# A change to a kernel

A Trainium2 kernel in raw Bass. Each change is traced through the code before it is run; then its result is given, and at the end why.

## The inputs

From the reference program:

~~~python
D_MODEL = 2048
BATCH = 1
SEQ = 256
DEPTH = 1
DN_HEADS = 16
DN_DK = 128
DN_DV = 128
DN_CONV = 4
DN_CHUNK = 64
DN_QK = DN_HEADS * DN_DK
DN_V = DN_HEADS * DN_DV
DA_HEADS = 16
DA_HEAD_DIM = 64
DA_V_DIM = 2 * DA_HEAD_DIM
DA_QK = DA_HEADS * 2 * DA_HEAD_DIM
DA_V = DA_HEADS * DA_V_DIM
Q_BLOCK = 128
D_FF = -(-8 * D_MODEL // (3 * 256)) * 256
DEEPNORM_ALPHA = (2 * DEPTH) ** 0.25
DEEPNORM_BETA = (8 * DEPTH) ** -0.25
LN_EPS = 1e-5
RMS_EPS = 1e-6
IN_SIZES = (DN_QK, DN_QK, DN_V, DN_V, DN_HEADS, DN_HEADS, DA_QK, DA_QK, DA_V, D_MODEL, D_MODEL)
D_IN = sum(IN_SIZES)
kernel_name = 'hybrid_gdn_diffattn_alibi_deepnorm'
_drawn_inputs = setup_inputs
def setup_inputs(seed: int = 0) -> dict:
    key = jax.random.key(seed)
    ks = jax.random.split(key, 16)
    f32 = jnp.float32
    bounds = _partition_bounds()
    def dense(k, shape, fan_in, gain=1.0):
        return jax.random.normal(k, shape, f32) * (gain * fan_in ** -0.5)
    col_scale = np.ones((D_IN,), np.float32)
    col_scale[bounds[2]:bounds[3]] = DEEPNORM_BETA
    col_scale[bounds[8]:bounds[9]] = DEEPNORM_BETA
    x = jax.random.normal(ks[0], (BATCH, SEQ, D_MODEL), f32)
    w_in = dense(ks[1], (DEPTH, D_MODEL, D_IN), D_MODEL) * jnp.asarray(col_scale)
    conv_w = dense(ks[2], (DEPTH, DN_CONV, 2 * DN_QK + DN_V), DN_CONV)
    a_log = jnp.log(jax.random.uniform(ks[3], (DEPTH, DN_HEADS), f32, 1.0, 16.0))
    dt = jnp.exp(jax.random.uniform(ks[4], (DEPTH, DN_HEADS), f32, math.log(1e-3), math.log(1e-1)))
    dt_bias = dt + jnp.log(-jnp.expm1(-dt))
    dn_norm_w = 1.0 + 0.02 * jax.random.normal(ks[5], (DEPTH, DN_DV), f32)
    da_lambda = 0.1 * jax.random.normal(ks[6], (DEPTH, 4, DA_HEAD_DIM), f32)
    da_norm_w = 1.0 + 0.02 * jax.random.normal(ks[7], (DEPTH, DA_V_DIM), f32)
    w_branch_a = dense(ks[8], (DEPTH, DN_V, D_MODEL), DN_V, DEEPNORM_BETA)
    w_branch_b = dense(ks[9], (DEPTH, DA_V, D_MODEL), DA_V, DEEPNORM_BETA)
    w_out = dense(ks[10], (DEPTH, D_MODEL, D_MODEL), D_MODEL, DEEPNORM_BETA)
    ln_g = 1.0 + 0.02 * jax.random.normal(ks[11], (DEPTH, 2, D_MODEL), f32)
    ln_b = 0.02 * jax.random.normal(ks[12], (DEPTH, 2, D_MODEL), f32)
    w_gate = dense(ks[13], (DEPTH, D_MODEL, D_FF), D_MODEL, DEEPNORM_BETA)
    w_up = dense(ks[14], (DEPTH, D_MODEL, D_FF), D_MODEL, DEEPNORM_BETA)
    w_down = dense(ks[15], (DEPTH, D_FF, D_MODEL), D_FF, DEEPNORM_BETA)
    return {'x': x, 'w_in': w_in, 'conv_w': conv_w, 'a_log': a_log, 'dt_bias': dt_bias,
            'dn_norm_w': dn_norm_w, 'da_lambda': da_lambda, 'da_norm_w': da_norm_w,
            'w_branch_a': w_branch_a, 'w_branch_b': w_branch_b, 'w_out': w_out,
            'ln_g': ln_g, 'ln_b': ln_b, 'w_gate': w_gate, 'w_up': w_up, 'w_down': w_down}
def setup_inputs(seed=0):
    import zlib
    import numpy as np
    out = dict(_drawn_inputs(seed))
    spreads = {}
    factors = {'a_log': 3.048, 'dn_norm_w': 8.0, 'da_lambda': 3.354, 'da_norm_w': 8.0}
    for name, (base, spread) in spreads.items():
        noise = np.random.default_rng([zlib.crc32(name.encode()), seed]).standard_normal(out[name].shape)
        drawn = base * np.exp(spread * noise) if base else spread * noise
        out[name] = __import__('jax').numpy.asarray(drawn.astype(out[name].dtype))
    for name, factor in factors.items():
        out[name] = (out[name] * factor).astype(out[name].dtype)
    return out
~~~

## The kernel

This version passes the check below. Parts that the changes do not touch are left out, as marked.

~~~python
import math
from contextlib import ExitStack
import numpy as np
import concourse.bass as bass
from concourse import mybir
F32 = mybir.dt.float32
I32 = mybir.dt.int32
F32R = mybir.dt.float32r
ALU = mybir.AluOpType
ACT = mybir.ActivationFunctionType
X = mybir.AxisListType.X
P = 128
D = 2048
SEQ = 256
TOK = SEQ // P
KC = D // P
HEADS = 16
HB = 4
NB = HEADS // HB
CH = 64
# ... lines 21 to 23 left out
NG = 512
# ... lines 25 to 29 left out
HEAD_SLOTS = [0, 5, 10, 15]
# ... lines 31 to 70 left out
for _n, _w in [("ident", P), ("after", P), ("same", P), ("upto", CH), ("eye", CH), ("incl", CH),
               ("pairs", CH), ("level", LEVELS * CH), ("negdist", 3 * P), ("slopes", HEADS)]:
# ... lines 73 to 86 left out
def build(nc, xT, xrow, weights, w_ab, consts, early, params, lam_in, ln_in, out):
    ctx = ExitStack()
    def sb(name, shape, dt=F32):
        return ctx.enter_context(nc.sbuf_tensor(name, shape, dt))
    def sem(name):
        return ctx.enter_context(nc.semaphore(name))
    with ctx:
        act_x = sb("act_x", [P, 2, KC, SEQ], F32R)
        act_a = sb("act_a", [P, 2, KC, SEQ], F32R)
        dn = ExitStack()
        def tmp(name, shape):
            return dn.enter_context(nc.sbuf_tensor(name, shape, F32))
        cT = tmp("cT", [P, 3, HB, SEQ])
# ... lines 100 to 103 left out
        T = tmp("T", [P, 8, CH])
        Pm = tmp("Pm", [P, 8, CH])
# ... lines 106 to 112 left out
        S = tmp("S", [P, HB, P])
# ... lines 114 to 117 left out
        act_b = sb("act_b", [P, 2, KC, SEQ], F32R)
# ... lines 119 to 131 left out
        sm = sb("sm", [P, 72])
# ... lines 133 to 140 left out
        qT = sb("qT", [P, HB, SEQ])
        kT = sb("kT", [P, HB, SEQ])
        vda = sb("vda", [P, TOK, NG])
        soft = sb("soft", [P, 9 * P])
        pr = soft[:, 0:6 * P].rearrange("p (m n) -> p m n", m=2)
        pT = soft[:, 6 * P:9 * P]
# ... lines 147 to 149 left out
        turned = soft[:, 0:4 * SEQ].rearrange("p (c s) -> p c s", c=4)
# ... lines 151 to 155 left out
        B = [ctx.enter_context(nc.psum_tensor(f"B{i}", [P, NG], F32)) for i in range(4)]
        def c(name):
            a, b = CONST[name]
            return cst[:, a:b]
# ... lines 160 to 163 left out
        B4 = [b[:, :].rearrange("p (h d) -> p h d", h=HB) for b in B]
        B8 = [b[:, :].rearrange("p (h d) -> p h d", h=8) for b in B]
        C8 = [b[:, 0:8 * SB].rearrange("p (h d) -> p h d", h=8) for b in B]
        TT, WT = Pm[:, :, 0:SB], Pm[:, :, SB:CH]
# ... lines 168 to 178 left out
        def conv_in(kind, h):
            if kind:
                return rawT[:, h, :]
            return B[h // 2][:, h % 2 * SEQ:(h % 2 + 1) * SEQ]
        def bc(ap, n):
            return ap.unsqueeze(2).broadcast_to([P, ap.shape[1], n])
        def rep(ap, m):
            return ap.unsqueeze(1).broadcast_to([P, m, ap.shape[1]])
# ... lines 187 to 196 left out
        xres = [b[:, :, :].rearrange("p h s -> p (h s)").rearrange("p (t n) -> p t n", t=TOK) for b in (qT, kT)]
        w_first = flat(AT[:, :, :])[:, 0:NG].rearrange("p (k c) -> p k c", c=2 * HEADS)
        w_ab2 = act_a[:, 0, 0:4, :].rearrange("p a b -> p (a b)").rearrange("p (k c) -> p k c", c=4 * HEADS)
        warm = flat(TTf[:, :, :])
        centre, sums = (flat(QKT[:, :, :])[:, i * P:(i + 1) * P] for i in range(2))
        vtok = flat(kT[:, :, :]).rearrange("p (a q x) -> p a q x", a=4, x=SB)
        turn_v, turn_o, turn_c = (nc.dram_tensor(n, (4, SB, 4, 8 * SB), F32).ap() for n in ("turn_v", "turn_o", "turn_c"))
        moved = flat(qT[:, :, :]).rearrange("p (a q i) -> p a q i", a=4, i=SB)
        rawT = flat(vda[:, :, :]).rearrange("p (h s) -> p h s", h=HB)
        turn_q, turn_w = (nc.dram_tensor(n, (4, SB, 4, 8 * SB), F32).ap() for n in ("turn_q", "turn_w"))
# ... lines 207 to 212 stand in the diff
            return (flat(hraw[:, :, :]) if last_four(jj) else gate_b(1))[:, a * P:b * P]
        def p_rows(jj):
            return p_at(jj, 0, 3)
        def p_spare(jj):
            return p_at(jj, 3, 5)
        def p_land(jj):
            return p_at(jj, 5, 8).rearrange("p (a m i) -> p a m i", a=4, i=SB)
        def o_rows(jj):
            return flat(hraw[:, :, :]) if last_four(jj) else gate_b(0)
        def o_land(jj):
            return landed(qT) if last_four(jj) else gate_b(2).rearrange("p (a q x) -> p a q x", a=4, x=SB)
# ... lines 224 to 226 left out
        xf = [b[:, t, :].rearrange("p (q s) -> p q s", q=4) for b in (hraw, vda) for t in range(TOK)]
# ... lines 228 to 266 left out
        counted = """pe_conv dve_raw dve_conv act_silu dve_cw act_tap
# ... lines 268 to 270 left out
            dve_oh dve_oS pe_oT act_oT dve_oT
            dve_qkT pe_s dve_s1 dve_mx act_exp dve_pd dve_pT pe_pv act_oss dve_oh2 dve_qkS dve_wS
            act_oT2 dve_oT2 dve_m pe_mT dve_turn act_mT dve_mT dve_qs pool_rs dve_ss pool_rinv dve_os pool_os pool_chain conv_chain build_chain scan_chain da_chain gain_chain""".split()
        N = {n: sem(n) for n in once + counted}
# ... lines 275 to 291 left out
        def hi(buf, k, n, t0=0, t1=SEQ):
            return buf[:, 0, bass.ds(k, n), t0:t1]
        def lo(buf, k, n, t0=0, t1=SEQ):
# ... lines 295 to 317 left out
        def _(sp):
# ... lines 319 to 344 left out
            sp.dma_start(vda[:, 0, 0:4 * CH], lam_in).then_inc(const_full, 16)
# ... lines 346 to 352 left out
            for i in range(6):
# ... lines 354 to 356 left out
                if 1 <= i < 5:
                    a = slice((i - 1) * NG, i * NG)
# ... lines 359 to 375 left out
        def _(pe):
            def mm(o, l, r, start=True, stop=True):
                return nc.tensor.matmul(o, l, r, start=start, stop=stop)
            def early_tile(n):
                piece = [i for i, (a, b) in enumerate(XP) if a <= TK * n < b][0]
                for f in range(2):
                    pe.wait_ge((x_hi, x_lo)[f], piece + 1)
                    for k in range(TK):
                        if f == 0:
                            pe.wait_ge(first_hi if n < HALVED and k == 0 else hi_done, n + 1)
                        for t in range(TOK):
                            mm(pg[0][t][:, :], act_x[:, f, TK * n + k, t * P:(t + 1) * P], whi[:, n, k, :],
                               n == f == k == 0, False)
                for k in range(TK):
                    pe.wait_ge(first_lo if n < HALVED and k == 0 else lo_done, n + 1)
                    for t in range(TOK):
                        last = mm(pg[0][t][:, :], act_x[:, 0, TK * n + k, t * P:(t + 1) * P], wlo[:, n, k, :], False, False)
                return last
            def gemm_tile(n, q, a, k0, pair, last):
# ... lines 395 to 400 left out
                for k in range(TK):
                    for t in range(TOK):
# ... lines 403 to 405 left out
                        mm(pg[pair][t][:, :], xh, whi[:, r, k, :], first, False)
                        mm(pg[pair][t][:, :], xh, wlo[:, r, k, :], False, False)
                        end = mm(pg[pair][t][:, :], xl, whi[:, r, k, :], False, last and k == TK - 1)
                end.then_inc(tile_used, 1)
            def half_tile(m, at, x, k0, pair, t, first, last):
                pe.wait_ge(hi_done, m + 1)
                pe.wait_ge(lo_done, m + 1)
                for k in range(TK):
                    xh = x[:, 0, k0 + k, t * P:(t + 1) * P]
                    xl = x[:, 1, k0 + k, t * P:(t + 1) * P]
                    mm(pg[pair][t][:, :], xh, at[0][:, k, :], first and k == 0, False)
                    mm(pg[pair][t][:, :], xh, at[1][:, k, :], False, False)
                    end = mm(pg[pair][t][:, :], xl, at[0][:, k, :], False, last and k == TK - 1)
                return end
            def prologue(s):
                if s in (3, 4):
# ... lines 422 to 424 left out
                    for k in range(8 * (s - 3), 8 * (s - 2)):
# ... lines 426 to 428 left out
                        for f in range(2):
                            last = mm(B[0][0:4 * HEADS, 0:SEQ], w_ab2[:, k, :], act_x[:, f, k, :],
# ... lines 431 to 433 left out
                if s == 5:
# ... lines 435 to 437 left out
                    for t in range(TOK):
                        last = mm(B[1][:, 32 * t:32 * t + 32], oh[0:4 * HEADS, t, :], pz[0:4 * HEADS, 3, :])
                    last.then_inc(N["pe_abT"], 1)
                if s == 8:
                    pe.wait_ge(N["dve_pro"], 1)
                    mm(B[3][:, 0:32], c("same"), g_all[:, :])
                    mm(B[3][:, 32:64], c("after"), g_all[:, :])
                    mm(B[3][:, 64:96], centre, g_all[:, :]).then_inc(N["pe_sc0"], 1)
                if s == 9:
                    pe.wait_ge(N["act_gc"], 1)
                    nc.tensor.transpose(B[3][0:SB, P:2 * P], pz[:, 1, :], ident).then_inc(N["pe_gT"], 1)
# ... lines 449 to 470 left out
            def sub(q):
                return slice(q * SB, (q + 1) * SB)
            def dn_build(j, s):
# ... lines 474 to 481 left out
                if s == 14:
                    pe.wait_ge(N["act_sqk"], 1 + 2 * j + 2)
                    pe.wait_ge(N["dve_ktail"], 1 + j + 1)
                    for t in range(TOK):
                        for h in range(HB):
                            kc = cT[:, 0, h, t * P:(t + 1) * P]
                            last = mm(B4[2 + t][:, h, :], kc, kc)
                    last.then_inc(N["pe_kk"], 1)
                if s in GROW:
                    k = GROW[s]
                    f0, f1 = SB if k == 0 else 0, SB if k == GROWN - 1 else CH
                    pe.wait_ge(N["dve_x"], 1 + GROWN * j + k + 1)
                    waits_end()
                    for i in range(8):
                        for q in range(4):
                            a = sub(q)
                            last = mm(B8[1][a, i, f0:f1], (Tc if k == 0 else Pc)[a, i, :], Pm[a, i, f0:f1])
                    last.then_inc(N["pe_x"], 1)
                if s == OFF_P:
                    pe.wait_ge(N["dve_t"], 1 + 2 * j + 1)
                    waits_end()
                    for i in range(8):
                        for q in (0, 2):
                            last = mm(C8[2][sub(q + 1), i, :], AT[sub(q), i, sub(q + 1)], Tc[sub(q), i, :])
                    last.then_inc(N["pe_p"], 1)
                if s == OFF_T:
                    pe.wait_ge(N["dve_p"], 1 + j + 1)
                    waits_end()
                    for i in range(8):
                        for q in (0, 2):
                            b = sub(q + 1)
                            last = mm(C8[1][sub(q), i, :], Pc[b, i, :], TT[b, i, :])
                    last.then_inc(N["pe_t"], 1)
                if s == OFF_64:
# ... lines 516 to 518 left out
                    for i in range(HB):
                        mm(B8[1][CH:P, i, :], AT[0:CH, i, CH:P], T[0:CH, i, :])
                        last = mm(B8[1][0:CH, HB + i, :], AT[0:CH, HB + i, CH:P], T[0:CH, HB + i, :])
                    last.then_inc(N["pe_p21"], 1)
                if s == OFF_64 + 1:
                    pe.wait_ge(N["act_p21"], 1 + j + 1)
                    waits_end()
                    for i in range(HB):
                        mm(B8[2][0:CH, i, :], Pm[CH:P, i, :], TTf[CH:P, i, CH:P])
                        last = mm(B8[1][0:CH, i, :], Pm[0:CH, HB + i, :], Pm[0:CH, i, :])
                    last.then_inc(N["pe_x21"], 1)
            def dn_scan(j, s, alone=False):
                if s == 0:
                    pe.wait_ge(N["act_silu"], 1 + 3 * j + 3)
                    for t in range(TOK):
                        for h in range(HB):
                            last = mm(B4[3 * t][:, h, :], cT[:, 0, h, t * P:(t + 1) * P], cT[:, 2, h, t * P:(t + 1) * P])
                        last.then_inc(N["pe_kq"], 1)
                s -= SCAN
                if s == 0:
                    pe.wait_ge(N["act_x21"], 1 + j + 1)
                    pe.wait_ge(N["dve_v"], 1 + 2 * j + 1)
                    for h in range(HB):
                        last = mm(B4[1][:, h, :], TTf[:, h, :], vr[:, 0, h, :])
                    last.then_inc(N["pe_z"], 1)
                if s == 1:
                    pe.wait_ge(N["dve_vn"], 1 + 2 * j + 1)
                    pe.wait_ge(N["dve_qk"], 1 + 2 * j + 2)
                    for h in range(HB):
                        last = mm(B4[2][:, h, :], ktail[:, h, :], vn[:, 0, h, :])
                    last.then_inc(N["pe_so"], 1)
                    for h in range(HB):
                        last = mm(B4[3][:, h, :], QKT[:, h, :], vn[:, 0, h, :])
                    last.then_inc(N["pe_so"], 1)
                if s == 2:
                    pe.wait_ge(N["act_s"], 1 + j + 1)
                    for h in range(HB):
                        mm(B4[1][:, h, :], cT[:, 0, h, P:SEQ], S[:, h, :])
                        last = mm(B4[0][:, h, :], cT[:, 2, h, P:SEQ], S[:, h, :])
                    last.then_inc(N["pe_ks"], 1)
                if s == 3:
                    pe.wait_ge(N["dve_r"], 1 + j + 1)
                    for h in range(HB):
                        last = mm(B4[2][:, h, :], TTf[:, HB + h, :], vr[:, 1, h, :])
                    last.then_inc(N["pe_z"], 1)
                if s == 4:
                    pe.wait_ge(N["dve_vn"], 1 + 2 * j + 2)
                    pe.wait_ge(N["act_o0"], 1 + j + 1)
                    for h in range(HB):
                        last = mm(B4[3][:, h, :], QKT[:, HB + h, :], vn[:, 1, h, :])
                    last.then_inc(N["pe_o1"], 1)
                    for t in range(TOK):
                        for h in range(HB):
                            last = nc.tensor.transpose(B4[t][:, h, :], cT[:, 2, h, t * P:(t + 1) * P], ident)
                    last.then_inc(N["pe_qtok"], 1)
                if alone and s in OT_SLOTS:
                    t = OT_SLOTS.index(s)
                    pe.wait_ge(N["dve_oh"], 1 + 2 * j + t + 1)
                    for h in range(HB):
                        last = nc.tensor.transpose(B4[2 + t][:, h, :], od[:, t, h, :], ident)
                    last.then_inc(N["pe_oT"], 1)
            def da_mix(j, s):
# ... lines 581 to 605 stand in the diff
                for t in range(TOK):
                    for i in range(4):
                        last = nc.tensor.transpose(B4[t][:, i, :], hraw[:, t, i * P:(i + 1) * P], ident)
                last.then_inc(N["pe_mT"], 1)
            def body(n, g, a, mixes=(), before=None):
                for i in range(4):
                    pair = i % 2
                    pe.wait_ge(evac[pair], g + i // 2)
# ... lines 614 to 621 left out
            for i in range(WARM):
                mm(B[3][:, :], warm[:, 0:P], warm[:, 0:NG])
# ... lines 624 to 712 left out
        def _(act):
# ... lines 714 to 743 left out
            def prologue(s):
# ... lines 745 to 748 left out
                if s == 5:
                    act.wait_ge(N["pe_ab"], 1)
                    copy(oh[0:4 * HEADS, :, :], B[0][0:4 * HEADS, 0:SEQ].rearrange("p (t d) -> p t d", t=TOK)
# ... lines 752 to 755 left out
                    nc.scalar.activation(pz[:, 3, 0:HEADS], par[:, slice(*PARAM["alog"])], ACT.Exp
                                         ).then_inc(N["act_pro"], 1)
                    for t in range(TOK):
                        last = nc.scalar.activation(scal[:, :, 4 * t:4 * t + 4],
                                                    B[1][:, 32 * t:32 * t + HEADS].rearrange("p (j h) -> p j h", h=HB),
# ... lines 761 to 765 left out
                if s == 9:
                    act.wait_ge(N["pe_sc0"], 1)
                    for t in range(TOK):
                        for f, at in (("eg", 0), ("tail", 32)):
                            a0 = SC[f][0] + 4 * t
                            last = nc.scalar.activation(scal[:, :, a0:a0 + 4],
                                                        B[3][:, at + HEADS * t:at + HEADS * t + HEADS]
                                                        .rearrange("p (j h) -> p j h", h=HB), ACT.Exp)
                    last.then_inc(N["act_tot"], 1)
                    for t in range(TOK):
                        by_t = B[3][:, 64 + HEADS * t:64 + HEADS * (t + 1)].rearrange("p (j h) -> p j h", h=HB)
# ... lines 777 to 781 left out
                    copy(sums[0:SB, :], B[3][0:SB, P:2 * P]).then_inc(N["act_gT"], 1)
# ... lines 783 to 817 left out
            def dn_conv(j, s):
                for kind, slots in enumerate(CONV_SLOTS):
# ... lines 820 to 849 left out
            def dn_build(j, s):
# ... lines 851 to 858 left out
                if s == 13:
                    act.wait_ge(N["pe_ktok"], 1 + j + 1)
                    act.wait_ge(N["dve_oh"], 1 + 2 * j)
                    for t in range(TOK):
                        for h in range(HB):
                            i = HB * t + h
                            last = nc.scalar.activation(QKT[:, i, :], B4[3 - 2 * t][:, h, :], ACT.Square,
# ... lines 866 to 871 left out
                if s == OFF_COPY:
                    act.wait_ge(N["dve_t"], 1 + 2 * j + 1)
                    for q in range(4):
                        a = slice(q * SB, (q + 1) * SB)
                        copy(TTf[a, :, a], TT[a])
                    for q in range(2):
                        a = slice(q * SB, (q + 1) * SB)
                        last = copy(T[a, :, a], Tc[a])
                    last.then_inc(N["act_tt"], 1)
                if s == OFF_64:
                    act.wait_ge(N["dve_t"], 1 + 2 * (j + 1))
                    act.wait_ge(N["act_tt"], 1 + j + 1)
                    copy(Pm[0:CH, 0:HB, :], TTf[CH:P, HB:8, CH:P])
                    act.wait_ge(N["pe_p21"], 1 + j + 1)
                    copy(Pm[CH:P, 0:HB, :], B8[1][CH:P, 0:HB, :])
                    copy(Pm[0:CH, HB:8, :], B8[1][0:CH, HB:8, :]).then_inc(N["act_p21"], 1)
                if s == OFF_64 + 1:
                    act.wait_ge(N["pe_x21"], 1 + j + 1)
                    copy(TTf[0:CH, 0:HB, CH:P], B8[2][0:CH, 0:HB, :], -1.0)
                    copy(TTf[0:CH, HB:8, CH:P], B8[1][0:CH, 0:HB, :], -1.0).then_inc(N["act_x21"], 1)
# ... lines 892 to 909 left out
            def dn_scan(j, s, alone=False):
# ... lines 911 to 920 left out
                if s == 5:
                    act.wait_ge(N["dve_o1"], 1 + j + 1)
                    nc.scalar.activation(QKT[:, :, :], od8, ACT.Square).then_inc(N["act_osq"], 1)
                    act.wait_ge(N["pe_qtok"], 1 + j + 1)
                    for t in range(TOK):
                        last = nc.scalar.activation(AT[:, 4 * t:4 * t + 4, :], B4[t], ACT.Square)
# ... lines 927 to 946 left out
            def da_evac(n, i, j, first):
                act.wait_ge(tile_used, n)
                what = ("q", "k", "v", "g")[i] if first else ("g", "q", "k", "v")[i]
                if first and what == "q":
                    act.wait_ge(c_kept, 32 * NB)
                    rows_out(i % 2, lambda t: hraw[:, t, :], scale=CH ** -0.5)
                if first and what == "k":
                    act.wait_ge(N["dve_qkT"], 1 + 1)
                    rows_out(i % 2, lambda t: hraw[:, t, :])
                if not first and what in "qk":
                    which = "qk".index(what)
                    act.wait_ge(N["dve_qkT"], 1 + 2)
# ... lines 959 to 961 left out
                    for t in range(TOK):
                        last = nc.scalar.activation(by_channel[:, t], pg[i % 2][t][:, :].rearrange("p (h b i) -> p h b i", h=HB, b=4),
                                                    ACT.Copy, scale=CH ** -0.5 if what == "q" else 1.0)
# ... lines 965 to 969 left out
                if what == "v":
                    act.wait_ge(N["pe_pv"], 1 + HB * j)
                    rows_out(i % 2, lambda t: vda[:, t, :])
                if what == "g":
                    act.wait_ge(N["dve_oT"], 1 + 2 * NB)
                    rows_out(i % 2, lambda t: gates[:, 0, t, bass.ds(NG * j, NG)])
            def da_mix(j, s):
                for h, s0 in enumerate(HEAD_SLOTS):
                    if s == s0 + 1:
                        act.wait_ge(N["dve_mx"], 1 + HB * j + h + 1)
                        for r, (a, b) in enumerate([(0, P), (P, 3 * P)]):
                            for m in range(2):
                                i = 2 * r + m
                                last = nc.scalar.activation(pr[:, m, a:b], pr[:, m, a:b], ACT.Exp,
                                                            bias=sm[:, 28 + i:29 + i], accum_out=sm[:, 32 + i:33 + i])
                        last.then_inc(N["act_exp"], 1)
                for h, s0 in enumerate(HEAD_SLOTS):
                    if s == PV_SLOTS[h]:
# ... lines 988 to 994 stand in the diff
                for b in range(4):
                    act.dma_start(dst[b * SB:(b + 1) * SB], scratch[:, :, b].rearrange("a x (q i) -> x a q i", i=SB)
                                  ).then_inc(full, 16)
            def qk_back(j, s):
                if s in DA_BACK:
                    which = DA_BACK.index(s)
                    act.wait_ge(q_kept, 16 * (2 * j + which - 1))
                    if which or not isinstance(j, int):
                        act.wait_ge(N["dve_qkS"], 2 * j + which - 1)
# ... lines 1004 to 1009 left out
            def oa_read(b):
                act.wait_ge(w_kept, 16 * (b + 1))
                if isinstance(b, int) and b == NB - 1:
                    act.wait_ge(N["pe_s"], 1 + HEADS)
# ... lines 1014 to 1034 left out
            def gb_evac(n, i):
                act.wait_ge(tile_used, n)
                if i == 0:
                    act.wait_ge(w_kept, 16 * (NB - 1))
                    act.wait_ge(N["dve_qkS"], 1 + 2 * (NB - 1))
# ... lines 1040 to 1076 left out
            def normalize(i, t, cq):
                act.wait_ge(N["act_var"], TOK * i + t + 1)
                yv = y[:, t, cq * NG:(cq + 1) * NG]
                nc.scalar.activation(yv, yv, ACT.Identity, bias=sm[:, 60 + t:61 + t], scale=sm[:, 58 + t:59 + t]
# ... lines 1081 to 1134 left out
            def up(n, g, cnt, place, cq=None):
                first = isinstance(n, int) and n == N_FFN
                for s in range(TPG - 1 if first else 0, 2 * TPG):
# ... lines 1138 to 1141 left out
                    if s == TPG - 1:
# ... lines 1143 to 1146 left out
                        for t in range(TOK):
                            last = nc.scalar.activation(vda[:, t, :], pg[0][t][:, :], ACT.Silu)
                        last.then_inc(evac[0], 1)
            def down(piece, n, g, tiles, buf, cnt, place):
                for s in range(4 * tiles):
# ... lines 1152 to 1159 left out
                    if piece == 2 and s == 3 * tiles:
                        nc.scalar.activation(sm[:, 66:67], sm[:, 56:57], ACT.Sqrt)
            ffn_walk(act, up, down)
            for t in range(TOK):
                act.wait_ge(N["dve_var"], t + 1)
                nc.scalar.activation(sm[:, 58 + t:59 + t], sm[:, 56 + t:57 + t], ACT.Sqrt).then_inc(N["act_root"], 1)
        @block.gpsimd
        def _(pool):
# ... lines 1168 to 1207 left out
            def os_root(i):
                pool.wait_ge(N["dve_os"], 1 + i + 1)
                root(sm[:, 48:50], sm[:, 42:44]).then_inc(N["pool_os"], 1)
# ... lines 1211 to 1224 left out
        def _(dve):
            V = nc.vector
            def tt(o, a, b, op):
                return V.tensor_tensor(o, a, b, op)
# ... lines 1229 to 1232 left out
            def stt(o, a, s, b, op0, op1):
                return V.scalar_tensor_tensor(out=o, in0=a, scalar=s, in1=b, op0=op0, op1=op1)
# ... lines 1235 to 1268 left out
            def prologue(s):
# ... lines 1270 to 1288 left out
                if s == 4:
# ... lines 1290 to 1296 left out
                    V.tensor_reduce(lam[:, :], vda[:, 1, 0:2 * CH].rearrange("p (a d) -> p a d", a=2), X, ALU.add
                                    ).then_inc(N["dve_lam"], 1)
                if s == 5:
                    dve.wait_ge(const_full, 48)
                    dve.wait_ge(N["pe_abT"], 1)
                    for t in range(TOK):
                        pro(tt(pz[:, 0, t * HEADS:(t + 1) * HEADS], B[1][:, 32 * t + HEADS:32 * t + 2 * HEADS], par[:, slice(*PARAM["dt"])],
                               ALU.add))
                    stt(pz[:, 1, :], pz[:, 0, :], -1.0, pz[:, 0, :], ALU.mult, ALU.max).then_inc(N["dve_sc0"], 1)
# ... lines 1306 to 1312 left out
                    for k in range(7, 0, -1):
                        pro(stt(e, e, 2.0 / (2 * k + 1), r2, ALU.add, ALU.mult))
                    pro(stt(e, e, 2.0, r, ALU.add, ALU.mult))
                    pro(stt(e, pz[:, 0, :], 0.0, e, ALU.max, ALU.add))
                    for t in range(TOK):
                        a = slice(t * HEADS, (t + 1) * HEADS)
                        pro(stt(g_all[:, a], e[:, a], -1.0, pz[:, 3, 0:HEADS], ALU.mult, ALU.mult))
                    dve.wait_ge(N["act_lam"], 1)
                    ts(lam[:, 0:1], lam[:, 0:1], lam[:, 1:2], ALU.subtract, LAMBDA_INIT, ALU.add).then_inc(N["dve_pro"], 1)
                if s == 6:
                    dve.wait_ge(N["act_beta"], 1)
                    beta = scal[:, :, slice(*SC["beta"])]
# ... lines 1325 to 1331 left out
            def g_next(j):
                dve.wait_ge(N["act_decay"], 1 + j)
                V.tensor_copy(gcur[:, :].unsqueeze(1), scal[:, bass.ds(j, 1), NCUR:NCUR + 8]).then_inc(N["dve_g"], 1)
            def dn_conv(j, s):
                if s == 4:
                    dve.wait_ge(N["act_tap"], 1 + 6 * j)
                    a0 = PARAM["conv"][0]
                    V.tensor_copy(cw[:, :, :, :].rearrange("p k h c -> p (k h c)").unsqueeze(1),
# ... lines 1340 to 1346 left out
                for kind, slots in enumerate(CONV_SLOTS):
# ... lines 1348 to 1352 left out
                    for back in range(1, CONV):
                        for i in range(2):
                            h = 2 * half + i
                            w = cw[:, kind, h, CONV - 1 - back:CONV - back]
                            dst = cT[:, kind, h, back:SEQ]
                            ins = stt(dst, conv_in(kind, h)[:, 0:SEQ - back], w, dst, ALU.mult, ALU.add)
# ... lines 1359 to 1362 left out
            def v_scaled(j, t):
                tt(vr[:, t].rearrange("p h (a x) -> p h a x", x=SB), by_source(vtok).rearrange("p (h t) a x -> p h t a x", t=TOK)[:, :, t],
                   d_("rinv")[:, HB * t:HB * (t + 1)].unsqueeze(2).unsqueeze(3).broadcast_to([P, HB, 4, SB]), ALU.mult
                   ).then_inc(N["dve_v"], 1)
            def dn_build(j, s, ch):
                if s == 12:
                    ch(V.tensor_copy(cur[:, :].unsqueeze(1), scal[:, bass.ds(j, 1), 0:NCUR]))
                if s == 1 and not isinstance(j, int):
                    g_next(j)
                if s == 13:
                    dve.wait_ge(N["act_sqk"], 1 + 2 * j + 1)
                    tt(ktail[:, :, :], B4[3], bc(s_("tail")[:, 0:HB], P), ALU.mult).then_inc(N["dve_ktail"], 1)
# ... lines 1375 to 1379 left out
                if s == 14:
                    dve.wait_ge(N["act_decay"], 1 + j + 1)
                    dve.wait_ge(N["pe_x21"], 1 + j)
                    ch(tt(AT[:, :, :], decm[:, :, :], bc(d_("e"), P), ALU.mult))
                if s == 15:
# ... lines 1385 to 1389 left out
                    for q in range(4):
                        a = slice(q * SB, (q + 1) * SB)
                        last = tt(WT[a], AT[a, :, a], rep(masks[:, 1, :], 8)[a], ALU.mult)
                    ch(last)
                if s == 16:
                    ch(V.transpose(Tc[:, :, :], rows_apart(WT)))
                    ch(tt(blocks_apart(Pc), blocks_apart(Tc), sel.unsqueeze(1).unsqueeze(3).broadcast_to([P, EB, SB // EB, EB]), ALU.mult))
                    V.tensor_reduce(a8, Pc[:, :, :].rearrange("p g (b x) -> p g x b", x=EB), X, ALU.add)
                    V.tensor_copy(t8, eye8.rearrange("p (r c) -> p r c", c=EB)).then_inc(N["dve_a8"], 1)
                if s == 19:
                    dve.wait_ge(N["pool_t8"], 1 + j + 1)
                    ch(tt(blocks_apart(Pc), t8.unsqueeze(2).broadcast_to([P, EB, SB // EB, EB]),
                          sel.unsqueeze(1).unsqueeze(3).broadcast_to([P, EB, SB // EB, EB]), ALU.mult))
                    ch(V.transpose(rows_apart(TT), Pc[:, :, :]))
                    V.transpose(Tc[:, :, :], TT).then_inc(N["dve_x"], 1)
                if s in GROW:
# ... lines 1406 to 1410 left out
                    else:
                        if k == 0:
                            ch(V.tensor_copy(WT, B8[1][:, :, SB:CH]))
# ... lines 1414 to 1416 left out
                        tt(Pc[:, :, :], Tc[:, :, :], rep(masks[:, k + 4, :], 8), ALU.mult).then_inc(N["dve_x"], 1)
                if s in MASK:
                    i = MASK.index(s)
                    ch(tt(decm[:, 4 * i:4 * i + 4, :], decm[:, 4 * i:4 * i + 4, :], rep(c("same"), 4), ALU.mult))
# ... lines 1421 to 1423 left out
                if s == OFF_T:
                    dve.wait_ge(N["pe_t"], 1 + j + 1)
                    for q in (0, 2):
                        a, b = (slice((q + o) * SB, (q + o + 1) * SB) for o in range(2))
                        ins = ts(TTf[a, :, b], C8[1][a], -1.0, ALU.mult)
                    ch(ins)
                    V.transpose(T[SB:CH, :, 0:SB], TTf[0:SB, :, SB:CH]).then_inc(N["dve_t"], 1)
# ... lines 1431 to 1439 left out
            def dn_scan(j, s, ch, alone=False):
# ... lines 1441 to 1450 left out
                if s == O_SCALED:
                    dve.wait_ge(N["pool_rs"], 1 + j + 1)
                    for t in range(TOK):
                        tt(od[:, t], od[:, t], bc(d_("rs")[:, HB * t:HB * (t + 1)], P), ALU.mult
# ... lines 1455 to 1462 left out
                if not alone and s in O_LO:
                    t = O_LO.index(s)
                    dve.wait_ge(N["act_oT"], 1 + 2 * j + 2)
                    tt(half_of(by_block(lo(act_a, HB * j, HB)), t), half_of(by_source(oT), t),
                       half_of(by_block(hi(act_a, HB * j, HB)), t), ALU.subtract).then_inc(N["dve_oT"], 1)
                s -= SCAN
                if s in (0, 3):
                    t = s // 3
                    dve.wait_ge(N["pe_z"], 1 + 2 * j + t + 1)
                    tt(vn[:, t], B4[1 + t], bc(d_("e")[:, HB * t:HB * (t + 1)], P), ALU.mult).then_inc(N["dve_vn"], 1)
                if s == 2:
                    dve.wait_ge(N["pe_ks"], 1 + j + 1)
                    eg = bc(s_("eg")[:, HB:2 * HB], P)
# ... lines 1476 to 1479 left out
                if s == 3:
                    dve.wait_ge(evac[1], 2 * j + 2)
                    ch(tt(zs8, zs8, rep(par[:, slice(*PARAM["dnw"])], 8), ALU.mult))
# ... lines 1483 to 1485 left out
                if s == 6:
# ... lines 1487 to 1492 left out
                    ch(stt(d_("qs"), d_("os"), 1.0 / P, d_("qs"), ALU.mult, ALU.add))
                    seed(d_("rs"), d_("qs")).then_inc(N["dve_qs"], 1)
                if alone and s - 1 in OT_SLOTS:
                    t = OT_SLOTS.index(s - 1)
                    dve.wait_ge(N["act_oT"], 1 + 2 * j + t + 1)
                    tt(lo(act_a, HB * j, HB, t * P, (t + 1) * P), B4[2 + t],
                       hi(act_a, HB * j, HB, t * P, (t + 1) * P), ALU.subtract).then_inc(N["dve_oT"], 1)
# ... lines 1500 to 1514 left out
                                chained("build_chain", BUILD_LINKS * j, dn_build, j, BUILD_LINKS),
                                lambda s: dn_conv(j, s)])
            def da_mix(j, s, ch):
                if s == 0:
                    a0 = CONST["slopes"][0]
                    ch(V.tensor_copy(sm[:, 44:48].unsqueeze(1), cst[:, a0:a0 + HEADS].rearrange(
                        "p (j h) -> p j h", j=NB)[:, bass.ds(j, 1), :]))
                for h, s0 in enumerate(HEAD_SLOTS):
# ... lines 1523 to 1530 stand in the diff
                        V.tensor_reduce(sm[:, 24:26], pr[:, :, 0:P], X, ALU.max)
                        ch(V.tensor_reduce(sm[:, 26:28], pr[:, :, P:3 * P], X, ALU.max))
                        ts(sm[:, 28:32], sm[:, 24:28], -1.0, ALU.mult).then_inc(N["dve_mx"], 1)
                    if s == s0 + 2:
                        dve.wait_ge(N["act_exp"], 1 + HB * j + h + 1)
                        ch(V.reciprocal(sm[:, 36:40], sm[:, 32:36]))
                        ch(ts(sm[:, 37:40:2], sm[:, 37:40:2], lam[:, 0:1], ALU.mult))
                        for r, (a, b) in enumerate([(0, P), (P, 3 * P)]):
                            ins = ts(pr[:, 1, a:b], pr[:, 1, a:b], sm[:, 37 + 2 * r:38 + 2 * r], ALU.mult)
# ... lines 1540 to 1542 left out
                        for m in range(3):
                            x0, x1 = (pr[:, i, m * P:(m + 1) * P].rearrange("p (b i) -> p b i", i=SB) for i in range(2))
                            r = min(m, 1)
                            ins = stt(p_rows(j).rearrange("p (b m i) -> p m b i", b=4, i=SB)[:, m], x0,
                                      sm[:, 36 + 2 * r:37 + 2 * r], x1, ALU.mult, ALU.subtract)
                        ins.then_inc(N["dve_pd"], 1)
                    if s == s0 + 8:
                        dve.wait_ge(p_full, 64 * (HB * j + h + 1))
                        dve.wait_ge(N["pe_pv"], 1 + HB * j + h)
                        V.transpose(pT.rearrange("p (m a x) -> p a m x", a=4, x=SB), p_land(j)).then_inc(N["dve_pT"], 1)
                for h in range(HB):
                    if s == PV_SLOTS[h]:
                        dve.wait_ge(N["act_oss"], 1 + HB * j + h + 1)
                        ch(ts(sm[:, 42:44], sm[:, 40:42], 1.0 / P, ALU.mult, RMS_EPS, ALU.add))
                        seed(sm[:, 48:50], sm[:, 42:44]).then_inc(N["dve_os"], 1)
                    if s == OH_SLOTS[h]:
# ... lines 1559 to 1565 stand in the diff
            def oa_rows(b):
                dve.wait_ge(N["dve_oh2"], 1 + HB * (b + 1))
                if last_four(b):
                    dve.wait_ge(p_kept, 16 * HEADS)
                else:
                    dve.wait_ge(N["dve_qkS"], 1 + 2 * (b + 1))
                V.transpose(o_rows(b).rearrange("p (b q x) -> p q b x", b=4, x=SB),
                            oh_all.rearrange("p q (b x) -> p q b x", x=SB)).then_inc(N["dve_wS"], 1)
            def oa_lo(b):
                dve.wait_ge(N["act_oT2"], 1 + b + 1)
# ... lines 1576 to 1585 left out
            def qk_rows(j, s):
                if s in DA_ROWS:
                    which = DA_ROWS.index(s)
                    dve.wait_ge(q_full, 64 * (2 * j + which - 1))
                    dve.wait_ge(N["pe_s"], 1 + HB * j)
                    V.transpose((qT, kT)[which][:, :, :].rearrange("p h (t a x) -> p a (h t) x", t=TOK, x=SB),
                                gate_b(0).rearrange("p (a q i) -> p a q i", a=4, i=SB)).then_inc(N["dve_qkS"], 1)
            def da_turns(s):
                for which, slots in enumerate(DA_TURN_FIRST):
# ... lines 1595 to 1599 left out
                    out = blocks_out((qT, kT)[which][:, :, :])
# ... lines 1601 to 1603 left out
                    if i == 15:
                        ins.then_inc(N["dve_qkT"], 1)
# ... lines 1606 to 1634 left out
            def branch(n, j, turn):
                for s in range(2 * TPG):
# ... lines 1637 to 1648 left out
                    if s == 2 * TPG - 1:
                        dve.wait_ge(tile_used, n + s + 1)
                        for t in range(TOK):
                            ins = tt(vda[:, t, :], pg[1][t][:, :], late[:, bass.ds(TOK * NG * j + NG * t, NG)], ALU.mult)
                        ins.then_inc(evac[1], 1)
                        dve.wait_ge(evac[1], 4 * NB + 2 + j + 1)
                        tt(hraw[:, :, :], hraw[:, :, :], vda[:, :, :], ALU.add).then_inc(N["dve_m"], 1)
# ... lines 1656 to 1659 left out
            for g in range(3):
# ... lines 1661 to 1678 left out
                for t in range(TOK):
                    ins = stt(y[:, t, g * NG:(g + 1) * NG], xres[g % 2][:, t, :], ALPHA, pg[g % 2][t][:, :],
# ... lines 1681 to 1687 left out
            def mean_var(t):
                lnc(V.bn_aggr(lnmv[:, t, :], lnst[:, t, :, :].rearrange("p g s -> p (g s)")))
                lnc(ts(sm[:, 56 + t:57 + t], lnmv[:, t, 1:2], LN_EPS, ALU.add))
                lnc(seed(sm[:, 58 + t:59 + t], sm[:, 56 + t:57 + t]))
            def newton(t):
                a, o, x = sm[:, 64:65], sm[:, 58 + t:59 + t], sm[:, 56 + t:57 + t]
                lnc(stt(a, o, -0.5, o, ALU.mult, ALU.mult))
                lnc(tt(a, a, x, ALU.mult))
                lnc(stt(o, a, 1.5, o, ALU.add, ALU.mult))
            def shift(t):
                stt(sm[:, 60 + t:61 + t], lnmv[:, t, 0:1], -1.0, sm[:, 58 + t:59 + t], ALU.mult, ALU.mult
                    ).then_inc(N["act_var"], 1)
            def finish(t):
                def centre(cq):
                    a = slice(cq * NG, (cq + 1) * NG)
                    return lnc.mark(stt(y[:, t, a], y[:, t, a], lnmv[:, t, 0:1], lnp[:, 0, a], ALU.subtract, ALU.mult))
                o, x, tmp = sm[:, 58 + t:59 + t], sm[:, 56 + t:57 + t], sm[:, 64:65]
# ... lines 1705 to 1713 left out
                k = lnc.mark(stt(tmp, o, -0.5, o, ALU.mult, ALU.mult))
# ... lines 1715 to 1718 left out
                lnc(stt(o, tmp, 1.5, o, ALU.add, ALU.mult))
                for cq in range(4):
                    a = slice(cq * NG, (cq + 1) * NG)
                    stt(y[:, t, a], y[:, t, a], o, lnp[:, 1, a], ALU.mult, ALU.add).then_inc(N["dve_x1"], 1)
# ... lines 1723 to 1739 left out
            def last_group(t):
                yv = y[:, t, 3 * NG:4 * NG]
                ins = stt(yv, xres[1][:, t, :], ALPHA, pg[1][t][:, :], ALU.mult, ALU.add)
# ... lines 1743 to 1859 left out
    same = (i[:, None] // CH == i[None, :] // CH)
# ... lines 1861 to 1895 left out
    at = {"q": 0, "k": qkv, "v": 2 * qkv, "z": 3 * qkv}
# ... lines 1897 to 1947 left out
~~~

## The check

Each version is built for the chip and then run in the instruction-level simulator with its race detector on. The run must end, and the outputs must be finite and agree with the reference within bounds. A version can fail by a data race, a semaphore race, a deadlock, NaN or inf, wrong values, a read of memory that it has not written, or a refusal by the build. The simulator fills memory that was never written with NaN and refuses most reads of bytes that still belong to an earlier tile.

## Change 1, to the kernel above

~~~diff
--- before.py
+++ after.py
@@ -207,6 +207,11 @@
         turn_p = nc.dram_tensor("turn_p", (4, SB, 4, 3 * SB), F32).ap()
         def landed(buf):
             return flat(buf[:, :, :]).rearrange("p (a q x) -> p a q x", a=4, x=SB)
+        def scored(h):
+            near = B[1][:, h % 2 * 2 * P:(h % 2 + 1) * 2 * P]
+            return [b.rearrange("p (m s) -> p m s", m=2) for b in (near, B[0 if h % 2 else 2][:, :])]
+        def weighted(h):
+            return B[3][:, h % 2 * SEQ:(h % 2 + 1) * SEQ]
         def last_four(jj):
             return isinstance(jj, int) and jj == NB - 1
         def p_at(jj, a, b):
@@ -581,25 +586,25 @@
                 for h, s0 in enumerate(HEAD_SLOTS):
                     if s == PV_SLOTS[h]:
                         pe.wait_ge(N["dve_pT"], 1 + HB * j + h + 1)
-                        pe.wait_ge(N["dve_oh2"], 1 + HB * j + max(h - 1, 0))
+                        pe.wait_ge(N["dve_oh2"], 1 + HB * j + h)
                         pe.wait_ge(N["dve_oT"], 1 + 2 * NB)
-                        o = B[3 if h % 2 == 0 else 0]
+                        o = weighted(h)
                         mm(o[:, 0:P], pT[:, 0:P], vda[:, 0, h * P:(h + 1) * P])
                         mm(o[:, P:2 * P], pT[:, P:2 * P], vda[:, 0, h * P:(h + 1) * P], True, False)
                         mm(o[:, P:2 * P], pT[:, 2 * P:3 * P], vda[:, 1, h * P:(h + 1) * P], False, True
                            ).then_inc(N["pe_pv"], 1)
                 for h, s0 in enumerate(HEAD_SLOTS):
-                    if s == s0:
+                    if s == s0 and h % 2 == 0:
                         pe.wait_ge(N["dve_qkT"], 1 + 2)
                         pe.wait_ge(N["dve_qkS"], 1 + 2 * j)
                         pe.wait_ge(N["dve_s1"], 1 + HB * j + h)
                         pe.wait_ge(N["dve_oT"], 1 + 2 * NB)
-                        for t in range(TOK):
-                            for m in range(2):
-                                a = slice(m * CH, (m + 1) * CH)
-                                last = mm(B[1 + m][:, t * P:t * P + (t + 1) * P],
-                                          qT[a, h, t * P:(t + 1) * P], kT[a, h, 0:(t + 1) * P])
-                        last.then_inc(N["pe_s"], 1)
+                        for hh in (h, h + 1):
+                            for t in range(TOK):
+                                for m in range(2):
+                                    a = slice(m * CH, (m + 1) * CH)
+                                    last = mm(scored(hh)[t][:, m, :], qT[a, hh, t * P:(t + 1) * P], kT[a, hh, 0:(t + 1) * P])
+                        last.then_inc(N["pe_s"], 2)
             def turn_rows(cnt, n):
                 pe.wait_ge(N["dve_m"], 1 + cnt + 1)
                 pe.wait_ge(N["dve_mT"], 1 + cnt)
@@ -988,7 +993,7 @@
                         act.wait_ge(N["pe_pv"], 1 + HB * j + h + 1)
                         for t in range(TOK):
                             last = nc.scalar.activation(p_spare(j)[:, t * P:(t + 1) * P],
-                                                        B[3 if h % 2 == 0 else 0][:, t * P:(t + 1) * P], ACT.Square,
+                                                        weighted(h)[:, t * P:(t + 1) * P], ACT.Square,
                                                         accum_out=sm[:, 40 + t:41 + t])
                         last.then_inc(N["act_oss"], 1)
             def blocks_back(scratch, dst, full):
@@ -1523,8 +1528,8 @@
                     if s == s0:
                         dve.wait_ge(N["pe_s"], 1 + HB * j + h + 1)
                         dve.wait_ge(N["dve_pd"], 1 + HB * j + h)
-                        for m in range(2):
-                            ins = stt(pr[:, m, :], c("negdist"), sm[:, 44 + h:45 + h], B[1 + m][:, 0:3 * P],
+                        for t, (a, b) in enumerate([(0, P), (P, 3 * P)]):
+                            ins = stt(pr[:, :, a:b], rep(c("negdist")[:, a:b], 2), sm[:, 44 + h:45 + h], scored(h)[t],
                                       ALU.mult, ALU.add)
                         ins.then_inc(N["dve_s1"], 1)
                         dve.wait_ge(N["dve_s1"], 1 + HB * j + h + 1)
@@ -1559,7 +1564,7 @@
                         dve.wait_ge(N["pool_os"], 1 + HB * j + h + 1)
                         dve.wait_ge(N["dve_wS"], 1 + j)
                         o = oh_all[:, 2 * h:2 * h + 2, :]
-                        ch(tt(o, B[3 if h % 2 == 0 else 0][:, 0:SEQ].rearrange("p (t d) -> p t d", t=TOK), bc(sm[:, 48:50], P),
+                        ch(tt(o, weighted(h).rearrange("p (t d) -> p t d", t=TOK), bc(sm[:, 48:50], P),
                               ALU.mult))
                         stt(o, o, 1.0 - LAMBDA_INIT, rep(par[:, slice(*PARAM["daw"])], TOK),
                             ALU.mult, ALU.mult).then_inc(N["dve_oh2"], 1)
~~~

### Trace

1. The hunks, in the diff's order.
- Hunk 1 adds `scored(h)` and `weighted(h)`. `scored` gives two views, a 256-column half of `B[1]` and all of `B[2]` (even h) or `B[0]` (odd h). `weighted` gives a 256-column half of `B[3]`.
- Hunk 2 (PE) raises the wait on `dve_oh2` from `max(h - 1, 0)` to `h` and moves PV output to `weighted(h)`. Scores for heads h and h+1 are now issued together at even slots, outputs go to `scored(hh)[t][:, m, :]`, and `pe_s` rises by 2.
- Hunk 3 (ScalarE) reads `weighted(h)` for the squares.
- Hunk 4 (VectorE) loops over t instead of m, with 3-D operands from `pr`, `negdist` and `scored(h)[t]`.
- Hunk 5 (VectorE) reads `weighted(h)` for `oh_all`.

2. Views of `scored`. `h % 2 * 2 * P` is 0 for even h and 256 for odd h, so near is columns 0:256 or 256:512 of `B[1]`. Split with m=2 it is [128, 2, 128]. The far view is 512 columns split into [128, 2, 256]. For t=0 the matmul has lhsT [64, 128] and rhs [64, 128], so the output is [128, 128]. For t=1 rhs is [64, 256] and the output [128, 256]. Every shape matches, and each output stays within one 2 KiB bank.

3. Is the VectorE instruction legal and equivalent? For t=0, `pr[:, :, 0:128]` is [128, 2, 128], `rep(c("negdist")[:, 0:128], 2)` is the same shape, and `scored(h)[0]` matches. For t=1 all are [128, 2, 256]. There is one PSUM tensor input, the scalar `sm[:, 44 + h:45 + h]` is [P, 1], and the output is in SBUF. The old form placed t=0 at columns 0:128 and t=1 at 128:384, which are the same positions in `pr`. The values agree.

4. The `pe_s` count. At j=0 it starts at 1. Head 0's slot raises it to 3, which satisfies VectorE's `1 + HB * j + h + 1` = 2 for h=0 and 3 for h=1. Head 2's slot raises it to 5, satisfying 4 and 5. At j=3 it runs from 13 to 17, and 17 is `1 + HEADS`, which `oa_read` waits for. `qk_rows` waits for `1 + HB * j`, reached only after the last pair of the preceding group. The increment sits on the pair's last matmul, and matmuls complete in program order, so it covers both heads.

5. Can a new score overwrite one not yet read? At h=2 the PE waits for `dve_s1` at `1 + HB * j + 2`, so VectorE has read heads 0 and 1 from banks 0, 1 and 2. At h=0 of the next group it waits for all four. While VectorE reads head 0, the pair has already finished, so the PE is not writing the other half of `B[1]` for head 1. That closes the read side within `da_mix`. The other users of bank 0 are not traced here; nothing is claimed about them.

6. PV in one bank. Head 1 writes columns 256:512 of `B[3]` while head 0's result lies in 0:256, and a read of head 0 during that write would collide. `pe.wait_ge(N["dve_oh2"], 1 + HB * j + h)` with h=1 needs 2, which is raised by head 0's final `stt`. That follows the chained `tt` that reads `weighted(0)`, and `pool_os` comes behind `act_oss`, so ScalarE's read is done as well. For h=3 the value is 4, head 2's finish. Could this tighter wait form a cycle? PE's PV for h would need VectorE's `OH_SLOTS[h-1]` work, which depends on head h-1's PV only. The values of `OH_SLOTS` and `PV_SLOTS` are left out, so the queue order cannot be completed here; the printed dependencies show no cycle.

7. Bits in `B[3]`. Head h's first matmul has start set and clears the bank's bits. The `P:2P` matmul starts, then the third adds to it directly behind. Nothing else opens a group between them, and head h-1's sums are complete. The accumulation is right.

8. Now the two m halves of the scores. `a = slice(m * CH, (m + 1) * CH)` makes m=0 contract over partitions 0:64 and m=1 over 64:128. Row position follows the start partition of the operands, so the two matmuls are in different row tiles of the array, 0 and 64. The Trainium skill's page on TensorE says matmuls in distinct row groups run concurrently, starting about 4 ns apart. Where do their outputs go? Before, `B[1 + m]` gave each row tile its own bank. Now, for head 0:
- t=0, m=0: rows 0:64, `B[1]` columns 0:128, all four quadrants.
- t=0, m=1: rows 64:128, `B[1]` columns 128:256, all four quadrants.
- t=1, m=0 and m=1: `B[2]` columns 0:256 and 256:512.

Head 1 does the same with `B[1]` columns 256:384 and 384:512, then both halves of `B[0]`. Disjoint columns do not help: the skill's page on PSUM states that two TensorE writes from different row tiles of one tiling mode into one bank × quadrant raise a collision; software has to order them.

9. Does anything order m=0 before m=1? The loop issues the two `mm` calls back to back, with no `wait_ge` or increment between them; the only `then_inc` is on the last of eight. In-order completion does not keep their streams apart, since the overlap is precisely what row tiling produces. Output M is 128 in both, so they share all quadrants, unlike the `GROW` matmuls, whose row tiles write separate quadrants `a = sub(q)`. `OFF_64 + 1` likewise sends rows 64:128 to `B8[2]` and rows 0:64 to `B8[1]`. The suspicion is confirmed: an unordered pair exists at the first score slot, j=0, h=0, t=0, and repeats for every head.

10. Remaining place: hunks 3 and 5 read the same `weighted(h)` that PV writes, 256 columns each, with matching [128, 2, 128] shape after the rearrange. Nothing there fails.

11. Weighing. Shapes, counts, buffer reuse and PV ordering hold on the printed lines. The certain fault is the pair of different-row-tile matmuls into one bank and the same quadrants, met at the first scores of the attention mix. It is a PSUM bank conflict with nothing ordering the two writes, and should be reported as a race before any value is compared. The remaining doubt is whether the detector checks two writes of the same engine.

Verdict before the run: it fails with a data race (chance of passing: 12 in 100).

### Result

The version failed with a data race.

~~~text
PsumBankConflict: PSUM bank conflict (core 0): PE WRITE(B1) and the earlier PE WRITE(B1) both use PSUM bank 5, partitions 0-31, and nothing orders them: the earlier instruction is PE instruction #2829 and engine PE is only synchronized with PE instructions through #2780. PSUM collision: two Tensor Engine matmuls from different row tiles (stationary operands at SBUF partitions 0 and 64, tiling mode 64x128) write the same PSUM bank quadrant (partitions 0-127 and 0-127) without ordering. The PE array runs different row tiles of one tiling mode concurrently; on trn2 this is NRT error 1004 (PSUM_COLLISION) at 4 or more fp32 columns per matmul and silently wrong sums at 1-2 columns.
Prior Instruction I-3643 :  PE Matmult wait:S[dve_oT]>=9 out=[dt.float32@B1_set:[[512, 128], [1, 128]]] in=[dt.float32@kT_set:[[1024, 64], [1, 128]], dt.float32@qT_set:[[1024, 64], [1, 128]]] start_tensor_calc=True stop_tensor_calc=True tile_size=(64, 128) tile_position=(0, 0) 
Current Instruction I-3644 :  PE Matmult out=[dt.float32@B1_set+128:[[512, 128], [1, 128]]] in=[dt.float32@kT_set+65536:[[1024, 64], [1, 128]], dt.float32@qT_set+65536:[[1024, 64], [1, 128]]] start_tensor_calc=True stop_tensor_calc=True tile_size=(64, 128) tile_position=(64, 0) 
  Fil
~~~

## Trying a fix

Steps 8 and 9 found this fault. The message's I-3643 (`tile_position=(0, 0)`) and I-3644 (`tile_position=(64, 0)`, 128 columns further in `B1`) are head 0's m=0 and m=1 near scores. The repair tried here orders the row tiles by a completion wait.

~~~diff
--- before.py
+++ after.py
@@ -211,4 +211,5 @@
             near = B[1][:, h % 2 * 2 * P:(h % 2 + 1) * 2 * P]
             return [b.rearrange("p (m s) -> p m s", m=2) for b in (near, B[0 if h % 2 else 2][:, :])]
+        row_half = sem("row_half")
         def weighted(h):
             return B[3][:, h % 2 * SEQ:(h % 2 + 1) * SEQ]
@@ -600,10 +601,12 @@
                         pe.wait_ge(N["dve_s1"], 1 + HB * j + h)
                         pe.wait_ge(N["dve_oT"], 1 + 2 * NB)
-                        for hh in (h, h + 1):
-                            for t in range(TOK):
-                                for m in range(2):
-                                    a = slice(m * CH, (m + 1) * CH)
+                        for m in range(2):
+                            a = slice(m * CH, (m + 1) * CH)
+                            if m == 1:
+                                pe.wait_ge(row_half, 2 * j + h // 2 + 1)
+                            for hh in (h, h + 1):
+                                for t in range(TOK):
                                     last = mm(scored(hh)[t][:, m, :], qT[a, hh, t * P:(t + 1) * P], kT[a, hh, 0:(t + 1) * P])
-                        last.then_inc(N["pe_s"], 2)
+                            last.then_inc(row_half if m == 0 else N["pe_s"], m + 1)
             def turn_rows(cnt, n):
                 pe.wait_ge(N["dve_m"], 1 + cnt + 1)
~~~

The four m=0 matmuls finish before any m=1 matmul starts, so no bank holds two row tiles at once. The next pair's m=0 writes follow `dve_s1`, hence `pe_s`. The new semaphore gains one per pair, matching `2 * j + h // 2 + 1`, and `pe_s` keeps its totals. Remaining risks are the semaphore total, unseen slot values behind the tighter `dve_oh2` wait, and faults that the early stop hid in `B[0]` or `B[3]`. A pass is more likely than not. Chance of passing: 77 in 100.

The patched version passed the check.

The pass confirms that one completed wait between the row tiles ends the conflict, and that the new count and slot order hold. It cures the fault and keeps paired scores and `weighted(h)`; it was not run on a chip. It gives up all overlap between the pair's m=0 and m=1 matmuls, including those in different banks, so it orders slightly more than each bank needs. The printed lines show no other place to mend.

## Why change 1 failed

The deciding rule is on the Trainium skill's PSUM page: different row tiles must not write one bank and quadrant at the same time, and software must order them. Before the change `B[1 + m]` gave each row tile its own bank, so the two needed no order.

A chip would be harmed too: the skill page reports error 1004 at 4 or more fp32 columns, and the outputs here are 128 and 256 columns wide. This kernel on a chip: not run.

The trace in hindsight. Steps 8 and 9 decided it, down to the first score slot.

One clause of step 6 is too strong: the `OH_SLOTS[h-1]` work does not depend on head h-1's PV only, since the printed lines also make it wait for `dve_wS` at `1 + j`. This has no bearing on the fault. The counts of steps 4 and 6 hold when recounted, and so does the contrast in step 9 with the `sub(q)` outputs and with `OFF_64 + 1`.

The failing run settled the doubt in step 11: the checker does compare two writes of the same engine. It stopped at the conflict, so it left open the other users of bank 0 in step 5 and the slot values in step 6. The patched version keeps the same banks and the tighter `dve_oh2` wait, and it passed: the check met no conflict and no deadlock there.

To carry over. When a change regroups PSUM outputs of matmuls whose operands start at different partitions such as 0 and 64, check that unordered row tiles still write different banks or different quadrants; disjoint columns in one bank do not suffice. Where row tiles of one tiling mode have to share a bank and a quadrant, a wait on the first tile's completion or an explicit drain must stand between them.
